# A change to a kernel

A Trainium2 kernel in raw Bass. Each change is traced through the code before it is run; then its result is given, and at the end why.

## The inputs

From the reference program:

~~~python
D_MODEL = 1024
BATCH = 1
SEQ = 256
DEPTH = 2
D_FF = 2816
N_EVEN = (DEPTH + 1) // 2
N_ODD = DEPTH // 2
N_ADA = 9
EPS = 1e-6
NEG_INF = -1e30
Q_BLOCK = 128
CONV_WIDTH = 512
CONV_GROUPS = 8
CONV_TAPS = 3
MLA_HEADS = 8
MLA_NOPE = 64
MLA_ROPE = 32
MLA_V = 64
Q_LORA = 256
KV_LORA = 128
ROPE_THETA = 10000.0
HY_IN = 3 * CONV_WIDTH + Q_LORA + KV_LORA + MLA_ROPE
HY_MIX = CONV_WIDTH + MLA_HEADS * MLA_V
NSA_HEADS = 16
NSA_KV_HEADS = 2
NSA_GROUP = NSA_HEADS // NSA_KV_HEADS
NSA_DK = 64
CMP_BLOCK = 32
CMP_STRIDE = 16
CMP_HID = 128
SLC_BLOCK = 64
N_SEL = 8
WINDOW = 512
FORCE_SCORE = 1e4
NSA_KV_W = 2 * NSA_KV_HEADS * NSA_DK
NSA_IN = NSA_HEADS * NSA_DK + 3 * NSA_KV_W + 3 * NSA_HEADS
N_MIXERS = 2
CONV_WIDTH_2 = 31
N_HEADS = 8
HEAD_DIM = 64
QK_WIDTH = N_HEADS * 2 * HEAD_DIM
V_WIDTH = N_HEADS * 2 * HEAD_DIM
RMS_EPS = 1e-6
SUBLN_EPS = 1e-5
LN_EPS = 1e-5
N_CONV_LAYERS = (DEPTH + 1) // 2
N_ATTN_LAYERS = DEPTH // 2
_drawn_inputs = setup_inputs
def setup_inputs(seed=0):
    out = dict(first_inputs(seed))
    for name, value in second_inputs(seed + 1).items():
        if name != "x":
            out[name + "_2"] = value
    return out
def setup_inputs(seed=0):
    import zlib
    import numpy as np
    out = dict(_drawn_inputs(seed))
    spreads = {}
    factors = {'norm_g': 3.615,
     'hy_q_norm': 8.0,
     'hy_kv_norm': 8.0,
     'nsa_cmp_pe': 21.264,
     'nsa_gate_b': 23.262,
     'attn_lambda_q1_2': 6.694,
     'attn_lambda_q2_2': 3.944,
     'conv_b_pw1_2': 2.667,
     'conv_ln_b_2': 2.809}
    for name, (base, spread) in spreads.items():
        noise = np.random.default_rng([zlib.crc32(name.encode()), seed]).standard_normal(out[name].shape)
        drawn = base * np.exp(spread * noise) if base else spread * noise
        out[name] = __import__('jax').numpy.asarray(drawn.astype(out[name].dtype))
    for name, factor in factors.items():
        out[name] = (out[name] * factor).astype(out[name].dtype)
    return out
~~~

## The kernel

This version passes the check below. Parts that the changes do not touch are left out, as marked.

~~~python
import math
from contextlib import ExitStack
from itertools import groupby
import numpy as np
import concourse.bass as bass
from concourse import mybir
F32 = mybir.dt.float32
F32R = mybir.dt.float32r
BF16 = mybir.dt.bfloat16
I32 = mybir.dt.int32
ALU = mybir.AluOpType
ACT = mybir.ActivationFunctionType
# ... lines 13 to 17 left out
KD = D // P
# ... lines 19 to 21 left out
SLAB = 2048
# ... lines 23 to 36 left out
    at = 0
# ... lines 38 to 66 left out
    def take(self, name, n=1):
        v = self.get(name, 0)
        self[name] = v + n
        return v
def program(nc, x_in, pos_in, vec_in, con_in, ada_in, stream_in, out):
    ctx = ExitStack()
    with ctx:
# ... lines 74 to 85 left out
        hf = sb("hf", [P, KD, T])
# ... lines 87 to 90 left out
        g_hi = sb("g_hi", [P, 2 * T], F32R)
        g_lo = sb("g_lo", [P, 2 * T], F32R)
        z_hi = sb("z_hi", [P, 2 * T], F32R)
        z_lo = sb("z_lo", [P, 2 * T], F32R)
# ... lines 95 to 102 left out
        gate = sb("gate", [P, KD])
# ... lines 104 to 107 left out
        ones = {n: sb(f"ones{n}", [P, P]) for n in (1024, 256, 128)}
# ... lines 109 to 125 left out
        sums = sb("sums", [P, 3, 8])
# ... lines 127 to 131 left out
        Y = ps("Y", [P, KD, T])
# ... lines 133 to 152 left out
        x_new = sem("x_new")
        sq_ready = sem("sq_ready")
        pair_ready = sem("pair_ready")
        y_ready = sem("y_ready")
# ... lines 157 to 194 left out
        yg_ready = sem("yg_ready")
        yg_last = sem("yg_last")
# ... lines 197 to 234 left out
        plan = [("begin",)]
        for n in range(6):
            layer, j = divmod(n, 3)
            plan.append(("norm", n))
            plan.append([("ffn", 2 * layer + j // 2), ("hybrid",) if layer == 0 else ("nsa",)][j == 1])
            plan.append(("add", n))
        plan.append(("final",))
        for n in range(6):
            layer, j = divmod(n, 3)
            plan.append(("norm", 6 + n))
            plan.append([("ffn", 4 + 2 * layer + j // 2), ("conformer",) if layer == 0 else ("diff",)][j == 1])
            plan.append(("add", 6 + n))
        plan.append(("end",))
        NSLAB = sum({"ffn": 3 * NSTEP, "hybrid": 14, "nsa": 16, "conformer": 12, "diff": 16}.get(kind, 0)
                    for kind, *_ in plan)
        SQ_DONE, n_sq = {}, 0
        for kind, *a in plan:
            if kind in ("norm", "final", "conformer") or kind == "add" and a[0] >= 6:
                n_sq += KD
            elif kind == "hybrid":
# ... lines 255 to 260 stand in the diff
        ADA_PE = 2
        WIDE = P
        def ada_chunks(buf):
# ... lines 264 to 273 left out
        DIFF_SLABS = [4 * part + j for j in range(4) for part in range(3)] + [12, 13, 14, 15]
        def score_bank(g, lead):
            b = g % (lead + 1)
            return Y[:, 2 * b:2 * b + 2, :].rearrange("p k t -> p (k t)") if b < 2 else AB[:, 0, :]
        def turn_bank(G):
            return Y[:, 4 + 2 * (G % 2):6 + 2 * (G % 2), :].rearrange("p k t -> p (k t)")
# ... lines 280 to 285 left out
        blocks = [hf[:, 2 * kv:2 * kv + 2, :].rearrange("p k t -> p (k t)")[:, 0:32 * NCMP] for kv in range(2)]
        kcz = small[:, 8:8 + 4 * NCMP].rearrange("p (m n) -> p m n", m=2)
        vblk = [hf[0:4 * NCMP, 6 + g, :] for g in range(2)]
# ... lines 289 to 291 left out
        diff_sums = sums[:, :, :].rearrange("p a b -> p (a b)")[:, 0:16].rearrange("p (s u) -> p s u", s=4)
# ... lines 293 to 299 left out
        def mla_groups():
            gs = []
            for t in range(TT):
                nk, n = (t + 1) * P, (4, 2)[t]
                for h in range(0, 8, n):
                    gs.append(dict(
                        units=[(qT[:, h + u, t * P:(t + 1) * P], kT[:, h + u, 0:nk]) for u in range(n)],
                        mask=(t * P, ident_b[:, :], causal_b[:, :]), nk=nk, room=nk, tiles=t + 1, batch=t, sums=h,
# ... lines 308 to 311 left out
        def nsa_groups():
            gs = []
            def keyed(j, t, branch, tiles):
                g, nk = j // 2, (t + 1) * P
                return dict(
# ... lines 317 to 319 left out
                    batch=4 * j + 2 * t + branch - 1, sums=4 * branch + 2 * (tiles[0] % 2), new=branch == 1,
# ... lines 321 to 323 left out
            for j in range(4):
                g = j // 2
                for t in range(TT):
# ... lines 327 to 329 left out
                    gs.append(dict(
# ... lines 331 to 333 left out
                        batch=4 * j + 2 * t, sums=0, new=False, flat=True, values=("cmp", 0),
# ... lines 335 to 337 left out
        def diff_groups():
            gs = []
            for pair in range(4):
                for t in range(TT):
                    for h in (2 * pair, 2 * pair + 1):
                        gs.append(dict(
                            units=[(qT[:, h, t * P:(t + 1) * P], kz[:, h, m, :],
                                    [(0, slope_b[:, h, :], dist_b[:, t, :])]) for m in range(2)],
                            nk=T, room=T, tiles=TT, batch=2 * pair + t, sums=(h % 2) * 2,
# ... lines 347 to 355 left out
        def y_bank(b):
            return Y[:, 2 * b:2 * b + 2, :].rearrange("p k t -> p (k t)")
        ysq = kT
        def by_token(banks):
            return banks.rearrange("p t (s n) -> p t s n", s=2)
        y_tok = by_token(Y[:, 0:2 * TT, :].rearrange("p (t s) n -> p t (s n)", t=TT))
        ab_tok = by_token(AB[:, :, :])
        def tok(t_):
            return t_[:, :].rearrange("p (t n) -> p t n", t=TT)
        def result_bank(eng, c, n, b):
            last = c["slab"] - c["ahead"] - 1
# ... lines 367 to 374 stand in the diff
        def _(sp):
            c = Count()
            def load(slot, slab, n):
                if not isinstance(n, int) or n:
                    sp.wait_ge(lo_done[slot], n)
                sp.dma_start(raw[slot][:, :], stream_in[bass.ds(slab, 1), :, :].rearrange("a p n -> (a p) n")
                             ).then_inc(raw_in[slot], 16)
# ... lines 382 to 384 left out
            def load_unit(slot, first, part, n):
                if not isinstance(n, int) or n:
                    sp.wait_ge(lo_done[slot], n)
                sp.dma_start(raw[slot][:, :].rearrange("p (s n) -> p s n", s=2),
                             stream_in[bass.ds(first, 2), :, part * SLAB // 2:(part + 1) * SLAB // 2].rearrange(
                                 "s p n -> p s n")).then_inc(raw_in[slot], 16)
            def next_unit(part):
                j = c.take("slab")
                load_unit(j % 3, j - part, part, j // 3)
            def load_ada(buf, q, done):
                if done is not None:
# ... lines 396 to 398 left out
            def begin():
                sp.dma_start(vec[:, :], vec_in).then_inc(vec_loaded, 16)
                load_ada(0, 0, None)
                for n, to in enumerate((kT[:, :, :].rearrange("p k t -> p (k t)"),
# ... lines 403 to 405 left out
                sp.dma_start(hf[:, :, :].rearrange("p k t -> p (k t)")[:, 0:NCON], con_in).then_inc(con_loaded, 16)
# ... lines 407 to 414 left out
            def ffn(f):
                q0, n_ada = ADA_FFN.get(f, (0, 0))
# ... lines 417 to 453 left out
            def end():
                for k in range(0, KD, 2):
                    sp.wait_ge(x_new, c["x_new"] - KD + k + 2)
                    sp.dma_start(out[:, k:k + 2, :], x[:, k:k + 2, :]).then_inc(stored, 16)
                sp.wait_ge(stored, 16 * KD // 2)
            steps = {"begin": begin, "ffn": ffn, "hybrid": hybrid, "nsa": lambda: mixer(NSA_SLABS),
                     "conformer": lambda: mixer(range(12)), "diff": lambda: mixer(DIFF_SLABS), "end": end,
                     "add": lambda n: c.take("x_new", KD), "final": lambda: c.take("x_new", KD)}
            for kind, *a in plan:
                if kind in steps:
                    steps[kind](*a)
        @block.tensor
        def _(pe):
# ... lines 467 to 480 left out
            def begin():
# ... lines 482 to 496 left out
                pe.wait_ge(act_ready, 1)
                pe.wait_ge(ada_in_[0], 16)
                keep_warm(10)
# ... lines 500 to 506 stand in the diff
                w = ada_chunks(0)
                for j in range(PAIR):
# ... lines 509 to 519 left out
            def sums(parts, ones_):
                for i, (done, n, sq) in enumerate(parts):
                    pe.wait_ge(done, n)
                    for t in range(TT):
                        mm = nc.tensor.matmul(M[:, t * WIDE:(t + 1) * WIDE], sq[:, t * P:(t + 1) * P], ones_[:, 0:WIDE],
                                              start=(i == 0 and t == 0), stop=(i == len(parts) - 1),
                                              skip_group_check=True)
                mm.then_inc(stat_ready, 1)
# ... lines 528 to 535 left out
                if fill:
                    keep_warm(fill[1])
            def stat(n_chunks, ones_, base=0):
# ... lines 539 to 551 stand in the diff
                    c.take("sq", KD)
# ... lines 553 to 559 stand in the diff
            def unit(slot):
                return [w[slot][:, :].rearrange("p (s k n) -> p k s n", s=2, k=KD // 2) for w in (hi, lo)]
            def mm3_tok(out_, k, t, w_hi, w_lo, start, stop):
# ... lines 563 to 566 left out
            def up(slot, part):
                w_hi, w_lo = unit(slot)
                for t in range(TT):
                    for kk in range(KD // 2):
                        k = part * KD // 2 + kk
                        mm = mm3_tok(ab_tok[:, t], k, t, w_hi[:, kk], w_lo[:, kk], k == 0, k == KD - 1)
                mm.then_inc(used[slot], 1)
            def first_up():
                c.take("half")
                js = [c.take("slab") for _ in range(2)]
                for part, j in enumerate(js):
                    pe.wait_ge(lo_done[j % 3], j // 3 + 1)
                    w_hi, w_lo = unit(j % 3)
                    for kk in range(KD // 2):
                        k = part * KD // 2 + kk
# ... lines 582 to 587 left out
                        for t in range(TT):
                            for w in (w_hi, w_lo):
                                nc.tensor.matmul(y_tok[:, t], h_hi[:, 0, t * P:(t + 1) * P], w[:, 0], start=w is w_hi,
# ... lines 591 to 603 left out
            def by_chunk(banks):
# ... lines 605 to 607 left out
                for i, (j, bank) in enumerate(zip(js, banks)):
                    s_ = j % 3
                    pe.wait_ge(*((lo_half, half) if i else (lo_done[s_], j // 3 + 1)))
                    for cc in range(2):
                        for w in (hi[s_], lo[s_]):
                            nc.tensor.matmul(bank[:, cc * T:(cc + 1) * T], w[:, cc * P:(cc + 1) * P], h_hi[:, 0, :],
                                             start=(cc == 0 and w is hi[s_]), stop=False, skip_group_check=True)
# ... lines 615 to 619 left out
                for k in range(1, KD):
                    wait_h(k)
                    for i, (j, bank) in enumerate(zip(js, banks)):
# ... lines 623 to 625 left out
                        for cc in range(2):
                            at = k * 2 * P + cc * P
                            mm = mm3(bank[:, cc * T:(cc + 1) * T], hi[s_][:, at:at + P], lo[s_][:, at:at + P],
                                     h_hi[:, k, :], h_lo[:, k, :], False, k == KD - 1,
# ... lines 630 to 645 stand in the diff
                q0, n_ada = ADA_FFN.get(f, (0, 0))
                g0 = c.take("g", NSTEP)
                first_up()
                if f >= 4:
                    sums([(acc_ready, f - 3, rstd)], ones[1024])
                    c.take("stat")
                ring = step_slots(c.take("slab", 3 * NSTEP - 3))
                def step(i, ada, first=False, last=False):
                    pe.wait_ge(lo_done[ring[0][0]], i + (ring[0][1] + 1))
                    up(ring[0][0], 0)
                    if first:
# ... lines 657 to 665 left out
                    down(ring[2][0], first=first, between=behind if last else None)
                    if not last:
                        behind()
                step(1, n_ada > 0, first=True)
                for ada, run in groupby(range(2, NSTEP - 1), lambda i: i <= n_ada):
                    run = list(run)
                    with pe.Fori(run[0], run[-1] + 1) as i:
                        step(i, ada)
                step(NSTEP - 1, NSTEP - 1 <= n_ada, last=True)
# ... lines 675 to 686 stand in the diff
                o = c.take("res")
                old = c.setdefault("hist", [])
                if o >= 2:
# ... lines 690 to 716 left out
            def out_product():
                c.take("h", KD)
                for j in range(4):
                    features([Y[:, 2 * j, :], Y[:, 2 * j + 1, :]], paced=(j == 0))
            def out_product_of(h0):
                parts_of = {}
                def part(j, chunks):
# ... lines 724 to 726 left out
                    for k in chunks:
                        pe.wait_ge(h_ready, h0 + k + 1)
                        for cc in range(2):
                            at = k * 2 * P + cc * P
                            mm = mm3(Y[:, 2 * j + cc, :], w_hi[:, at:at + P], w_lo[:, at:at + P], h_hi[:, k, :],
# ... lines 732 to 734 left out
                return part
# ... lines 736 to 820 left out
            def hybrid():
# ... lines 822 to 834 left out
                s0 = c.take("sq", 3)
                for k in range(3):
                    pe.wait_ge(sq_ready, s0 + k + 1)
# ... lines 838 to 933 left out
            def nsa():
                by_chunk([y_bank(0), y_bank(1)])
                features(halves(result("a")))
                def parts(w, outs, which):
# ... lines 938 to 1029 left out
                part = out_product_of(c["h"])
# ... lines 1031 to 1041 left out
            def conformer():
# ... lines 1043 to 1060 left out
                s0 = c.take("sq", KD)
# ... lines 1062 to 1064 left out
            def diff():
# ... lines 1066 to 1118 left out
                beside = {4 * (pair - 1) + i: make(pair) for pair in range(1, 4)
                          for i, make in enumerate((queries, keys, keys_then_values, values))}
                part = out_product_of(c["h"])
                beside.update({12: lambda: turn_pair(0), 13: lambda: turn_pair(1), 16: lambda: part(0, range(0, 4))})
                attention(diff_groups(), LEAD["diff"], beside)
                part(1, range(0, 4))
                turn_pair(2)
                turn_pair(3)
                for j in range(2):
                    part(j, range(4, KD))
                c.take("h", KD)
                for j in range(2, 4):
                    features([Y[:, 2 * j, :], Y[:, 2 * j + 1, :]])
            steps = {"begin": begin, "norm": norm, "ffn": ffn, "add": add, "final": final, "hybrid": hybrid, "nsa": nsa,
                     "conformer": conformer, "diff": diff}
            for kind, *a in plan:
                if kind in steps:
                    steps[kind](*a)
# ... lines 1137 to 1147 stand in the diff
            for kind, *a in plan:
# ... lines 1149 to 1157 stand in the diff
        def _(act):
            c = Count()
            def link(ins):
# ... lines 1161 to 1163 left out
            def split(slot, n):
                if not isinstance(n, int) or n:
                    act.wait_ge(used[slot], n)
                act.wait_ge(raw_in[slot], n * 16 + 16)
                nc.scalar.activation(hi[slot][:, :], raw[slot][:, :], ACT.Copy).then_inc(hi_done[slot], 1)
            def next_slab():
                if c.get("ahead", 0):
# ... lines 1171 to 1174 left out
            def ahead(n=2):
                n = min(n, NSLAB - c.get("slab", 0))
# ... lines 1177 to 1179 left out
            def begin():
                act.wait_ge(vec_loaded, 16)
                nc.scalar.activation(cact[:, :], v("c", 0, 8), ACT.Silu).then_inc(act_ready, 1)
                act.wait_ge(const_ready, 1)
# ... lines 1184 to 1190 stand in the diff
                act.wait_ge(stat_ready, c.take("stat") + 1)
# ... lines 1192 to 1201 stand in the diff
                nc.scalar.activation(turns_[96:128, :], qT[96:128, 1, :], ACT.Sin, scale=small[96:128, 3:4])
                nc.scalar.activation(turns_[64:96, :], qT[64:96, 3, :], ACT.Sin).then_inc(rope_ready, 1)
            def norm(n):
                c.take("hh", KD)
                if n in DEFERRED:
                    g = pre_gain(n)
                    for k in range(KD):
                        act.wait_ge(x_new, c["x_new"] - KD + k + 1)
                        nc.scalar.activation(h_hi[:, k, :], x[:, k, :], ACT.Copy, scale=g[:, k:k + 1]
                                             ).then_inc(hh_ready, 1)
                        nc.scalar.activation(hf[:, k, :], x[:, k, :], ACT.Square).then_inc(sq_ready, 1)
# ... lines 1213 to 1219 stand in the diff
                    if n < 6:
                        nc.scalar.activation(h_hi[:, k, :], hf[:, k, :], ACT.Identity,
                                             bias=modv(n // 3, 3 * (n % 3), k)).then_inc(hh_ready, 1)
                    else:
                        nc.scalar.activation(h_hi[:, k, :], hf[:, k, :], ACT.Copy).then_inc(hh_ready, 1)
            def g_split(g, to=g_hi):
                act.wait_ge(g_turned, g + 1)
                nc.scalar.activation(to[:, :], N[:, :], ACT.Copy).then_inc(ghi_done, 1)
            def ffn(f):
# ... lines 1229 to 1234 left out
                def silu_of(a, slot, n):
                    act.wait_ge(used[slot], n)
                    if f >= 4:
                        for t in range(TT):
                            ins = nc.scalar.activation(silu[:, t * T:(t + 1) * T], a[:, t], ACT.Silu,
                                                       scale=root[:, t:t + 1])
# ... lines 1241 to 1243 left out
                def step(i, a_, slot_b, n_b, first=False, a=True):
                    if first and f >= 4:
# ... lines 1246 to 1248 left out
                    if not (first and f >= 4):
# ... lines 1250 to 1254 left out
                step(1, y_tok[:, :, A], (j0 - 1) % 3, (j0 - 1) // 3 + 1, first=True)
# ... lines 1256 to 1266 left out
                g_split(g0 + NSTEP - 1, z_hi)
# ... lines 1268 to 1271 left out
                    next_slab()
                c["ahead"] = n_ahead
            def add(n):
# ... lines 1275 to 1281 stand in the diff
                                if b < 3:
                                    split(j % 3, j // 3)
                                else:
                                    c["slab"] = j
                            j = last - 3 + b
# ... lines 1287 to 1307 stand in the diff
                c["base"] = c["slab"] - c["ahead"]
            def ready(j):
                j += c["base"]
# ... lines 1311 to 1322 left out
            def attention(groups, lead, beside=None, evict=None):
                g0 = c.take("grp", len(groups))
                b0 = c.take("batch", groups[-1]["batch"] + 1)
                for s_, gr in enumerate(groups):
# ... lines 1327 to 1333 left out
                    if "new" in gr:
                        if gr["new"] and gr["sums"] == 4 and gr["batch"] >= 4:
                            act.wait_ge(o_read, bt - 3)
                        to_sums = nsums[:, gr["batch"] // 2 % 2, :]
                    elif "maps" in gr:
# ... lines 1339 to 1341 left out
                    else:
                        if gr["sums"] == 0 and bt >= 3:
                            act.wait_ge(o_read, bt - 2)
                        to_sums = sums[:, bt % 3, :]
                    for u in range(gr.get("heads", len(gr["units"]))):
                        at = u * gr["room"]
                        ins = nc.scalar.activation(
                            pr[:, G % 3, at:at + gr["nk"]], score_bank(s_, lead)[:, at:at + gr["nk"]], ACT.Exp,
                            bias=nmax[:, G % 4, u:u + 1], accum_out=to_sums[:, gr["sums"] + u:gr["sums"] + u + 1])
# ... lines 1351 to 1357 left out
            def turn(n_chunks, gain_=None, first=0, own=None):
                for m in range(n_chunks // 2):
                    bk = bank() if own is None else own
                    act.wait_ge(turned, c.take("turned") + 1)
                    for cc in range(2):
                        k = first + 2 * m + cc
                        scale = 1.0 if gain_ is None else gain_
                        nc.scalar.activation(h_hi[:, k, :], halves(bk)[cc], ACT.Copy, scale=scale
                                             ).then_inc(hh_ready, 1)
            def hybrid():
# ... lines 1368 to 1371 left out
                for n, (to, k1) in enumerate(((0, 2), (2, 1))):
# ... lines 1373 to 1376 left out
                    for k in range(k1):
                        nc.scalar.activation(hf[:, to + k, :], vt[:, n, k * T:(k + 1) * T], ACT.Square
                                             ).then_inc(sq_ready, 1)
# ... lines 1380 to 1398 left out
                nc.scalar.activation(z_hi[:, 0:T], hf[:, 3, :], ACT.Copy).then_inc(lat_hi, 1)
# ... lines 1400 to 1438 left out
            def nsa():
# ... lines 1440 to 1453 left out
                for kv in range(2):
                    act.wait_ge(blk_ready, kv + 1)
                    nc.scalar.activation((g_hi, z_hi)[kv][:, 0:32 * NCMP], blocks[kv], ACT.Copy).then_inc(cmp_hi, 1)
# ... lines 1457 to 1471 left out
                nc.scalar.activation(gate_rows, y_bank(2)[0:48, 0:T], ACT.Copy).then_inc(gate_copied, 1)
# ... lines 1473 to 1482 left out
                def queries(j, bk):
                    ready((6, 9, 10, 11)[j])
                    read(nc.scalar.activation(qT[:, 2 * j:2 * j + 2, :].rearrange("p k t -> p (k t)"), bk, ACT.Copy,
                                              scale=0.125))
# ... lines 1487 to 1506 left out
            def conformer():
                def diagonals(k):
                    if k >= 4:
                        act.wait_ge(dw_part, k - 3)
                    for tap in range(taps_dve[k], TAPS):
                        ins = nc.scalar.activation(diagonal(k, tap), ident[:, :], ACT.Copy,
                                                   scale=v("w_dw", tap * KD + k))
# ... lines 1514 to 1528 left out
                for k in range(KD):
                    act.wait_ge(cen_ready, k + 1)
                    nc.scalar.activation(hf[:, k, :], qT[:, k, :], ACT.Square).then_inc(sq_ready, 1)
# ... lines 1532 to 1534 left out
                for k in range(KD + 1):
                    if k < KD:
                        act.wait_ge(ln_u, k + 1)
                        nc.scalar.activation(kT[:, k, :], hf[:, k, :], ACT.Silu, bias=v("ln_b", k)).then_inc(ln_silu, 1)
                    if k:
                        act.wait_ge(ln_silu, k)
                        nc.scalar.activation(h_hi[:, k - 1, :], kT[:, k - 1, :], ACT.Copy).then_inc(hh_ready, 1)
                sqrt_table()
                next_slab()
            def diff():
# ... lines 1545 to 1573 left out
                nc.scalar.activation(small[:, 6:8], bank()[:, 0:2], ACT.Exp, scale=float(P)).then_inc(lam_exp, 1)
# ... lines 1575 to 1602 left out
        def _(dve):
# ... lines 1604 to 1608 left out
            def split(slot, n):
                dve.wait_ge(hi_done[slot], n + 1)
                nc.vector.tensor_tensor(lo[slot][:, :], raw[slot][:, :], hi[slot][:, :].bitcast(F32),
                                        ALU.subtract).then_inc(lo_done[slot], 1)
# ... lines 1613 to 1623 left out
            def low_part(j, part):
                slot, at = j % 3, slice(part * SLAB // 2, (part + 1) * SLAB // 2)
                dve.wait_ge(hi_done[slot], j // 3 + 1)
                nc.vector.tensor_tensor(lo[slot][:, at], raw[slot][:, at], hi[slot][:, at].bitcast(F32), ALU.subtract
                                        ).then_inc(lo_done[slot] if part else lo_half, 1)
# ... lines 1629 to 1648 left out
            def begin():
# ... lines 1650 to 1691 left out
                dve.wait_ge(rstd_ready, c["stat"] - c.get("unspread", 0))
# ... lines 1693 to 1711 left out
            def rsqrt(y, value, t, done=None):
                link(nc.vector.tensor_scalar(y.bitcast(I32), value.bitcast(I32), -0.5, float(0x5f3759df),
                                             ALU.mult, ALU.add))
                for step in range(3):
                    link(nc.vector.tensor_tensor(t, value, y, ALU.mult))
                    link(nc.vector.scalar_tensor_tensor(t, t, -0.5, y, ALU.mult, ALU.mult))
                    last = nc.vector.scalar_tensor_tensor(y, t, 1.5, y, ALU.add, ALU.mult)
                    if step == 2 and done is not None:
                        last.then_inc(done, 1)
                    else:
                        link(last)
            def root_of(eps, scale=None):
# ... lines 1724 to 1728 left out
                for step in range(3):
# ... lines 1730 to 1734 left out
                    last = step == 2 and scale is None
                    for t in range(TT):
                        y = root[:, t:t + 1]
                        dve.wait_ge(dve_link, at + t + 1)
                        nc.vector.scalar_tensor_tensor(y, tmp[:, t:t + 1], 1.5, y, ALU.add, ALU.mult
                                                       ).then_inc(root_ready if last else dve_link, 1)
# ... lines 1741 to 1762 left out
            def rstd_of(eps, scale=None, copy=True):
                root_of(eps, scale)
                dve.wait_ge(rstd_ready, c["stat"] - c.get("unspread", 0))
# ... lines 1766 to 1771 left out
            def square_sum(n):
                dve.wait_ge(sq_ready, SQ_DONE["norm", n])
                for m in (KD // 2, KD // 4):
                    link(nc.vector.tensor_tensor(hf[:, 0:m, :], hf[:, 0:m, :], hf[:, m:2 * m, :], ALU.add))
                nc.vector.tensor_tensor(rstd[:, :], hf[:, 0, :], hf[:, 1, :], ALU.add).then_inc(acc_ready, 1)
            def norm(n):
# ... lines 1778 to 1792 left out
                if n:
                    root_of_sqrt()
                    dve.wait_ge(rstd_ready, c["stat"] - c.get("unspread", 0))
# ... lines 1796 to 1827 left out
            def gate_lo(g, to_hi=g_hi, to_lo=g_lo):
# ... lines 1829 to 1831 left out
            def ffn(f):
                q0, n_ada = ADA_FFN.get(f, (0, 0))
# ... lines 1834 to 1846 left out
                def step(i, b, out_, mac_, a, first=False):
                    if first and f >= 4:
                        split(sb_, i + nb)
                    gated(i + (g0 - 1), b)
                    if not (first and f >= 4):
# ... lines 1852 to 1860 left out
                step(1, y_tok[:, :, B], False, n_ada > 0, True, first=True)
# ... lines 1862 to 1869 left out
                gate_lo(g0 + NSTEP - 1, z_hi, z_lo)
# ... lines 1871 to 1873 left out
                    c["mod"] = q0 + n_ada
            def add(n):
                c.take("x_new", KD)
# ... lines 1877 to 1883 stand in the diff
                            mod_out(c.pop("last_mod"))
                        dve.wait_ge(ada_mod, c["mod"])
                        g_src = modv(n // 3, 3 * (n % 3) + 2, 0, KD)
# ... lines 1887 to 1889 left out
                    ins = nc.vector.tensor_scalar(gate[:, :], g_src, half, None, ALU.mult)
# ... lines 1891 to 1895 left out
                    if n == 7:
                        link(nc.vector.tensor_tensor(gate_bias[:, :], gate[:, :], v("b_pw2", 0, KD), ALU.mult))
                def first_low():
                    if n_ahead:
                        split(j0 % 3, j0 // 3)
                def second_low():
# ... lines 1902 to 1913 stand in the diff
                        else:
                            nc.vector.tensor_scalar(hf[:, k, :], Y[:, k, :], gate[:, k:k + 1],
                                                    gate_bias[:, k:k + 1] if n == 7 else None, ALU.mult,
                                                    *([ALU.add] if n == 7 else [])).then_inc(yg_ready, 1)
                if n % 3 == 1:
                    gates_()
                    out_of(0)
                    first_low()
                    out_of(1)
                    if n < 6:
                        out_of(2)
                    second_low()
                    second_half()
                    if n >= 6:
                        out_of(2)
# ... lines 1929 to 1939 stand in the diff
                if n < 6:
                    return
                root_of_sqrt()
                dve.wait_ge(rstd_ready, c["stat"] - c.get("unspread", 0))
                by_act = n % 3 != 1
                if by_act:
# ... lines 1946 to 1955 stand in the diff
                        j = max(k - 1, 0)
                        dve.wait_ge(dve_link, c["link"] - (1 if 0 < k < KD else 0))
                        nc.vector.tensor_tensor(x[:, j, :], x[:, j, :], hf[:, j, :], ALU.add).then_inc(x_new, 1)
# ... lines 1959 to 1962 left out
            def final():
                c.take("x_new", KD)
                root_of_sqrt()
                dve.wait_ge(rstd_ready, c["stat"] - c.get("unspread", 0))
                for k in range(KD + 1):
                    if k < KD:
                        nc.vector.scalar_tensor_tensor(x[:, k, :], x[:, k, :], v("final_g", k), N[:, 0:T],
                                                       ALU.mult, ALU.mult).then_inc(x_new, 1)
# ... lines 1971 to 1985 left out
            def reciprocals(bt, n):
                link(nc.vector.tensor_scalar(rec[:, 0:n], sums[:, bt % 3, 0:n], 1e-20, None, ALU.max))
                link(nc.vector.reciprocal(rec[:, 0:n], rec[:, 0:n]))
            def combine(G, gr):
                s_ = diff_sums[:, gr["batch"] % 4, gr["sums"]:gr["sums"] + 2]
# ... lines 1991 to 1996 left out
            def attention(groups, lead, batch, beside=None):
# ... lines 1998 to 2000 left out
                for s_ in range(n + lead + 2):
                    if s_ < n:
                        G, gr = g0 + s_, groups[s_]
                        nu = gr.get("heads", len(gr["units"]))
# ... lines 2005 to 2029 left out
            def turn(n_chunks, gain_=None, first=0, own=None):
                for m in range(n_chunks // 2):
                    bk = bank() if own is None else own
                    dve.wait_ge(hh_ready, c["hh"] - KD + first + 2 * m + 2)
# ... lines 2034 to 2042 left out
            def hybrid():
# ... lines 2044 to 2062 left out
                dve.wait_ge(rstd_ready, c["stat"] - c.get("unspread", 0))
# ... lines 2064 to 2078 left out
                nc.vector.tensor_tensor(hf[64:96, 1, :], hf[64:96, 1, :], rstd[64:96, :], ALU.add).then_inc(kr_sum, 1)
# ... lines 2080 to 2234 left out
            def conformer():
# ... lines 2236 to 2247 left out
                def taps(j):
# ... lines 2249 to 2264 left out
                    for k in (j, j + 1):
                        dve.wait_ge(dw_part, 2 * (k // 2) + 2)
                        nc.vector.tensor_tensor(qT[:, k, :], qT[:, k, :], Y[:, k, :], ALU.add).then_inc(dw_done, 1)
# ... lines 2268 to 2279 left out
                dve.wait_ge(rstd_ready, c["stat"] - c.get("unspread", 0))
# ... lines 2281 to 2291 left out
            def diff():
# ... lines 2293 to 2304 left out
                def last_pairs():
                    first = diff_sums[:, :, 0:4:2]
# ... lines 2307 to 2320 left out
                def batch(b_, bt):
# ... lines 2322 to 2328 left out
                    first = diff_sums[:, 2 * pair % 4:2 * pair % 4 + 2, 0:4:2]
# ... lines 2330 to 2377 left out
def all_slabs(i):
    for layer in range(2):
        for half in range(2):
            w13 = i["ff_w13"][layer, half]
            if half:
# ... lines 2383 to 2398 left out
                else:
                    w = i["nsa_w_in"][0]
                    yield from wide(w[:, 0:1024])
                    kc, vc, ks, vs, kw, vw = (w[:, 1024 + n * P:1024 + (n + 1) * P] for n in range(6))
# ... lines 2403 to 2423 left out
def vectors(i):
# ... lines 2425 to 2428 left out
    parts = {
# ... lines 2430 to 2464 left out
~~~

## The check

Each version is built for the chip and then run in the instruction-level simulator with its race detector on. The run must end, and the outputs must be finite and agree with the reference within bounds. A version can fail by a data race, a semaphore race, a deadlock, NaN or inf, wrong values, a read of memory that it has not written, or a refusal by the build. The simulator fills memory that was never written with NaN and refuses most reads of bytes that still belong to an earlier tile.

## Change 1, to the kernel above

~~~diff
--- before.py
+++ after.py
@@ -255,6 +255,21 @@
                 n_sq += 3
             if kind == "norm" or kind == "add" and a[0] >= 6:
                 SQ_DONE[kind, a[0]] = n_sq
+        X_BEFORE, YG_BEFORE, n_x, n_yg = {}, {}, 0, 0
+        for kind, *a in plan:
+            if kind == "add":
+                X_BEFORE[a[0]], YG_BEFORE[a[0]] = n_x, n_yg
+                if a[0] >= 6:
+                    n_yg += KD - (a[0] % 3 != 1)
+            if kind in ("add", "final"):
+                n_x += KD
+        TAIL = ((KD - 2,), (0, 1), (2, 3), (4, 5), (KD - 1,))
+        BANKS = ((0, 1), (2, 3), (4, 5), (6, 7))
+        def tail_first(kind, n=6):
+            return (n % 3 != 1) if kind == "add" else n > 0 and n % 3 != 2
+        def place(kind, n=6):
+            ks = [k for part in (TAIL if tail_first(kind, n) else BANKS) for k in part]
+            return {k: i for i, k in enumerate(ks)}
         ADA_FFN = {0: (4, 10), 1: (16, 10), 2: (26, 8), 3: (34, 2)}
         ADA_MIX = (14, 15)
         ADA_BEGIN = 4
@@ -367,8 +382,8 @@
             if n % 3 == 1:
                 j = last - 3 + b
                 eng.wait_ge(used[j % 3], j // 3 + 1)
-            elif b < 3:
-                eng.wait_ge(y_ready, 3 * (n // 3 * 2 + n % 3 // 2) + b + 1)
+            elif b < len(TAIL) - 1:
+                eng.wait_ge(y_ready, 4 * (n // 3 * 2 + n % 3 // 2) + b + 1)
             else:
                 eng.wait_ge(used[last % 3], last // 3 + 1)
         @block.sync
@@ -500,7 +515,7 @@
                 pe.wait_ge(ada_in_[2], 32)
                 matvec(1, 2)
                 acc_cols(0, 1, ada_acc)
-                tree_sums(hf)
+                tree_sums(hf, "norm", 0)
                 keep_warm(10)
                 acc_cols(2, 2, gf)
                 pe.wait_ge(ada_late[0], 16)
@@ -539,13 +554,15 @@
                 s0 = c.take("sq", n_chunks)
                 sums([(sq_ready, s0 + k + 1, hf[:, base + k, :]) for k in range(n_chunks)], ones_)
                 spread()
-            def tree_sums(sq):
-                s0, p0 = c.take("sq", KD), c.take("pair", 3)
-                sums([(sq_ready, s0 + 5, sq[:, 4, :]), (sq_ready, s0 + 6, sq[:, 5, :]),
-                      (pair_ready, p0 + 3, sq[:, 0, :]), (sq_ready, s0 + 7, sq[:, 6, :]),
-                      (sq_ready, s0 + 8, sq[:, 7, :])], ones[1024])
-            def stat_tree(sq):
-                tree_sums(sq)
+            def tree_sums(sq, kind, n=6):
+                s0, p0, at = c.take("sq", KD), c.take("pair", 3), place(kind, n)
+                parts = [(sq_ready, s0 + at[k] + 1, sq[:, k, :]) for k in (4, 5, 6, 7)]
+                early = 3 if tail_first(kind, n) else 2
+                if early == 3:
+                    parts = [parts[2], parts[0], parts[1], parts[3]]
+                sums(parts[:early] + [(pair_ready, p0 + 3, sq[:, 0, :])] + parts[early:], ones[1024])
+            def stat_tree(sq, kind, n=6):
+                tree_sums(sq, kind, n)
                 spread(fill=(4, 5))
             def norm(n):
                 if n in DEFERRED:
@@ -553,7 +570,7 @@
                 elif n >= 6:
                     stat(KD, ones[1024])
                 elif n:
-                    stat_tree(hf)
+                    stat_tree(hf, "norm", n)
                 c.take("h", KD)
             def wait_h(k):
                 pe.wait_ge(h_ready, c["h"] - KD + k + 1)
@@ -630,16 +647,22 @@
                                      skip_group_check=True)
                         if k == KD - 1:
                             mm.then_inc(used[s_], 1)
-            def down(slot, t_hi=g_hi, t_lo=g_lo, first=False, last=False, between=None):
-                for n in range(KD):
-                    if n == KD // 2 and between:
+            def down(slot, t_hi=g_hi, t_lo=g_lo, first=False, last=None, between=None):
+                for i, n in enumerate(range(KD) if last is None else [k for part in TAIL for k in part]):
+                    if i == KD // 2 and between:
                         between()
+                    if last is not None and n == KD - 1:
+                        if last < 6:
+                            pe.wait_ge(x_new, X_BEFORE[last] + 1)
+                        else:
+                            pe.wait_ge(sq_ready, SQ_DONE["add", last] - KD + 1)
+                            pe.wait_ge(yg_ready, YG_BEFORE[last] + 1)
                     for cc in range(2):
                         at = cc * D + n * P
                         mm = mm3(Y[:, n, :], hi[slot][:, at:at + P], lo[slot][:, at:at + P],
                                  t_hi[:, cc * T:(cc + 1) * T], t_lo[:, cc * T:(cc + 1) * T],
                                  first and n % 2 == 0 and cc == 0, False, skip_group_check=True)
-                    if last and n % 2 and n < KD - 1:
+                    if last is not None and n in (KD - 2, 1, 3, 5):
                         mm.then_inc(y_ready, 1)
                 mm.then_inc(used[slot], 1)
             def ffn(f):
@@ -675,12 +698,12 @@
                 j = c.take("slab")
                 pe.wait_ge(lo_done[j % 3], j // 3 + 1)
                 pe.wait_ge(glo_done, g0 + NSTEP)
-                down(j % 3, z_hi, z_lo, last=True)
+                down(j % 3, z_hi, z_lo, last=f // 2 * 3 + f % 2 * 2)
             def add(n):
                 if n >= 6:
-                    stat_tree(ysq)
+                    stat_tree(ysq, "add", n)
             def final():
-                stat_tree(hf)
+                stat_tree(hf, "final")
             READERS = {"a": read_act, "d": read_dve, "c": cu_done, "y": yc_done, "h": hid_ready, "m": cmp_copied,
                        "g": gate_in, "e": lam_exp}
             def result(*readers):
@@ -1137,11 +1160,11 @@
         @block.gpsimd
         def _(pool):
             c = Count()
-            def tree(sq):
-                s0, p0 = c.take("sq", KD), c.take("pair", 3)
-                pool.wait_ge(sq_ready, s0 + 2)
+            def tree(sq, kind, n=6):
+                s0, p0, at = c.take("sq", KD), c.take("pair", 3), place(kind, n)
+                pool.wait_ge(sq_ready, s0 + at[1] + 1)
                 nc.gpsimd.tensor_tensor(sq[:, 0, :], sq[:, 0, :], sq[:, 1, :], ALU.add).then_inc(pair_ready, 1)
-                pool.wait_ge(sq_ready, s0 + 4)
+                pool.wait_ge(sq_ready, s0 + at[3] + 1)
                 nc.gpsimd.tensor_tensor(sq[:, 2, :], sq[:, 2, :], sq[:, 3, :], ALU.add).then_inc(pair_ready, 1)
                 pool.wait_ge(pair_ready, p0 + 2)
                 nc.gpsimd.tensor_tensor(sq[:, 0, :], sq[:, 0, :], sq[:, 2, :], ALU.add).then_inc(pair_ready, 1)
@@ -1149,9 +1172,9 @@
                 if kind == "conformer" or kind == "norm" and a[0] >= 6:
                     c.take("sq", KD)
                 elif kind in ("norm", "final"):
-                    tree(hf)
+                    tree(hf, kind, *a)
                 elif kind == "add" and a[0] >= 6:
-                    tree(ysq)
+                    tree(ysq, kind, *a)
                 elif kind == "hybrid":
                     c.take("sq", 3)
         @block.scalar
@@ -1184,7 +1207,7 @@
                 sqrt_table()
                 act.wait_ge(x_loaded, 16)
                 act.wait_ge(const_ready, 2)
-                squares()
+                squares("norm", 0)
                 deviation()
                 ahead(2)
             def deviation(eps=eps_):
@@ -1192,10 +1215,10 @@
                 nc.scalar.activation(root[:, :], M[:, 0:TT * WIDE:WIDE], ACT.Abs_reciprocal_sqrt, bias=eps[:, 0:1]).then_inc(sqrt_ready, 1)
             def sqrt_table():
                 nc.scalar.activation(eps_[:, 1:2], eps_[:, 0:1], ACT.Abs_reciprocal_sqrt)
-            def squares():
-                for k in range(KD):
+            def squares(kind, n=6):
+                for k, i in place(kind, n).items():
                     if c.get("x_new"):
-                        act.wait_ge(x_new, c["x_new"] - KD + k + 1)
+                        act.wait_ge(x_new, c["x_new"] - KD + i + 1)
                     nc.scalar.activation(hf[:, k, :], x[:, k, :], ACT.Square).then_inc(sq_ready, 1)
             def rope_tables():
                 act.wait_ge(rope_in, 1)
@@ -1213,7 +1236,7 @@
                     return
                 u0 = c.take("u", KD)
                 if n:
-                    squares()
+                    squares("norm", n)
                     deviation()
                 for k in range(KD):
                     act.wait_ge(u_ready, u0 + k + 1)
@@ -1275,7 +1298,7 @@
                 c.take("x_new", KD)
                 if n >= 6:
                     last = c["slab"] - c["ahead"] - 1
-                    for b in range(KD // 2):
+                    for b, ks in enumerate(TAIL if n % 3 != 1 else BANKS):
                         if n % 3 == 1:
                             if b:
                                 j = c.take("slab")
@@ -1287,21 +1310,19 @@
                             act.wait_ge(used[j % 3], j // 3 + 1)
                         else:
                             result_bank(act, c, n, b)
-                        for k in (2 * b, 2 * b + 1):
+                        for k in ks:
                             bias = v("b_pw2", k) if n == 7 else 0.0
                             nc.scalar.activation(ysq[:, k, :], Y[:, k, :], ACT.Square, bias=bias).then_inc(sq_ready, 1)
                     if n % 3 == 1:
                         c["ahead"] = 2
                     else:
                         act.wait_ge(gate_set, c.take("gate_set") + 1)
-                        for k in (KD - 2, KD - 1):
-                            nc.scalar.activation(hf[:, k, :], Y[:, k, :], ACT.Copy, scale=gate[:, k:k + 1]
-                                                 ).then_inc(yg_last, 1)
+                        k = KD - 1
+                        nc.scalar.activation(hf[:, k, :], Y[:, k, :], ACT.Copy, scale=gate[:, k:k + 1]
+                                             ).then_inc(yg_last, 1)
                     deviation()
             def final():
-                for k in range(KD):
-                    act.wait_ge(x_new, c["x_new"] - KD + k + 1)
-                    nc.scalar.activation(hf[:, k, :], x[:, k, :], ACT.Square).then_inc(sq_ready, 1)
+                squares("final")
                 deviation()
                 c.take("x_new", KD)
             def start_mixer():
@@ -1877,7 +1898,6 @@
                 half = 0.5 if n % 3 != 1 else 1.0
                 j0 = c["slab"]
                 n_ahead = min(2, NSLAB - j0)
-                yg0 = (n - 6) * KD - 2 * c.get("by_act", 0)
                 def gates_():
                     if n < 6:
                         if c.get("last_mod"):
@@ -1902,12 +1922,13 @@
                     if n_ahead:
                         low_part(j0 + 1, 0)
                         c["half_of"] = j0 + 1
+                parts, at = TAIL if n % 3 != 1 else BANKS, place("add", n)
                 def out_of(b):
                     if n < 6:
                         result_bank(dve, c, n, b)
                     else:
-                        dve.wait_ge(sq_ready, SQ_DONE["add", n] - KD + 2 * b + 2)
-                    for k in (2 * b, 2 * b + 1):
+                        dve.wait_ge(sq_ready, SQ_DONE["add", n] - KD + at[parts[b][-1]] + 1)
+                    for k in parts[b]:
                         if n < 6:
                             nc.vector.scalar_tensor_tensor(x[:, k, :], Y[:, k, :], gate[:, k:k + 1], x[:, k, :],
                                                            ALU.mult, ALU.add).then_inc(x_new, 1)
@@ -1929,11 +1950,8 @@
                     out_of(3)
                 else:
                     gates_()
-                    out_of(0)
-                    out_of(1)
-                    out_of(2)
-                    if n < 6:
-                        out_of(3)
+                    for b in range(5 if n < 6 else 4):
+                        out_of(b)
                     second_low()
                 c["slab"] += n_ahead
                 c["ahead"] = n_ahead
@@ -1946,10 +1964,10 @@
                     c.take("by_act")
                 for k in range(KD + 2):
                     if k < KD:
-                        if by_act and k >= KD - 2:
-                            dve.wait_ge(yg_last, 2 * c["by_act"])
+                        if by_act and k == KD - 1:
+                            dve.wait_ge(yg_last, c["by_act"])
                         else:
-                            dve.wait_ge(yg_ready, yg0 + k + 1)
+                            dve.wait_ge(yg_ready, YG_BEFORE[n] + at[k] + 1)
                         nc.vector.tensor_tensor(hf[:, k, :], hf[:, k, :], N[:, 0:T], ALU.mult).then_inc(dve_link, 1)
                         c.take("link")
                     if k == 0 or 2 <= k <= KD:
~~~

### Trace

1. The diff, hunk by hunk.
- Setup: `X_BEFORE`, `YG_BEFORE` count `x_new` and `yg_ready` before each add; `TAIL`, `BANKS`, `tail_first` and `place` give a chunk order.
- `result_bank`: four `y_ready` counts per ffn instead of three.
- PE `begin`, `tree_sums`, `stat_tree`, `norm`: `sq_ready` waits go through `place`.
- PE `down`: the last call writes `Y` in the order 6,0,1,2,3,4,5,7, and waits on `x_new`, or `sq_ready` and `yg_ready`, before chunk 7.
- PE `ffn`, `add`, `final`: pass the add number and kind.
- Pool `tree`: waits through `place`.
- Scalar `squares`, `norm`, `final`: squares in `place` order.
- Scalar `add`: squares of `Y` into `ysq` in `TAIL` order; the gated copy only for chunk 7, one `yg_last`.
- Vector `add`: `yg0` goes; `out_of` walks `parts`; vector now gates chunk 6; `yg_ready` and `yg_last` waits are recounted.

2. Layout. KD is 8 and T is 256, so a chunk of `Y` is 1 KiB a partition and chunks 2b, 2b+1 share bank b. Chunks 6 and 7 share bank 3. `place` in `TAIL` order gives 6→0, 0→1, 1→2, 2→3, 3→4, 4→5, 5→6, 7→7. The Trainium skill, "PSUM — Partial Sum Buffer", states that two engines on one bank and quadrant at once collide even at disjoint columns, reads against reads included. Bank 3 is therefore followed access by access.

3. Counts. The adds n<6 give `X_BEFORE` 0, 8, ..., 40; `final` adds 8, so `X_BEFORE[6]` is 56. `YG_BEFORE` runs 6→0, 7→7, 8→15, 9→22, 10→29, 11→37. Vector raises `yg_ready` for parts 0..3 of `TAIL` (7 chunks) when n%3 != 1 and for 8 chunks otherwise, which matches `KD - (a[0] % 3 != 1)`. `last = f // 2 * 3 + f % 2 * 2` maps f=0,1,2,3,4,7 to 0,2,3,5,6,11, the add that follows each ffn. With f=0, `last` is 0, and every test is written `is not None`, so zero is handled.

4. `y_ready`. The last `down` raises it after chunks 6, 1, 3, 5, four times an ffn, and `used[slot]` after chunk 7. `result_bank` waits for `4 * (n // 3 * 2 + n % 3 // 2) + b + 1`: n=0 gives 1..4, n=2 gives 5..8, n=11 gives 29..32. b=4 waits on `used`. The Trainium skill, "TensorE: Matmul & The Clock Gate", states that matmuls complete in program order, so each count covers its chunks. The last `down` has `first=False`, so no `start` flag moves and the accumulation order per chunk is unchanged.

5. Bank 3 for n<6. Does PE write chunk 7 while vector reads chunk 6? Vector's `out_of(0)` waits `y_ready`, reads `Y[:, 6, :]` and raises `x_new` to `X_BEFORE[n] + 1`. PE holds chunk 7 behind `pe.wait_ge(x_new, X_BEFORE[last] + 1)`. Vector reads chunk 7 after `used`. Can the new wait hang? `gates_()` precedes `out_of(0)` and waits on `ada_mod` and `mod_out`; those bodies are left out. In the passing order `gates_()` already precedes reads of `Y`, and nothing printed ties it to chunk 7.

6. Bank 3 for n=6, 8, 9, 11. The chain: PE writes 6, `y_ready`; scalar squares `Y[:, 6, :]`, the first `sq_ready` of the add; vector waits `SQ_DONE - KD + at[6] + 1`, that same count, then reads chunk 6 and raises `yg_ready` to `YG_BEFORE[n] + 1`; PE waits for both counts, then writes 7; scalar waits `used`, squares chunk 7 and copies it. Vector's read of 6 completes before PE writes 7, so before scalar touches bank 3 again. Vector runs `range(4)` and never reads chunk 7 from PSUM. For banks 0..2 vector waits counts 3, 5, 7, the square of each bank's second chunk, after which scalar is on another bank. No cycle shows: scalar's first square needs only `y_ready`, and `gate_set` comes from vector's `gates_()`.

7. The new write `hf[:, 6, :]` by vector, n≥6. Who last read it? Before an ffn add, `square_sum` on vector reads `hf[:, 4:8]` under `link`, and scalar's square into it precedes that through `sq_ready`. The set `DEFERRED` is left out. The write follows `y_ready` through `sq_ready`, as the writes of chunks 0..5 do. Its reader waits `yg_ready` at `YG_BEFORE[n] + at[6] + 1`; chunk 0 waits +2, chunk 5 waits +7. Chunk 7 waits `yg_last` at `c["by_act"]`: 1, 2, 3, 4, with one increment per such add. Each semaphore has one incrementing engine.

8. `x_new` order against `squares`. Norm n follows add n-1. Adds 0, 2, 3 raise `x_new` in `TAIL` order and precede norms 1, 3, 4; `n > 0 and n % 3 != 2` is true for those. Adds 1, 4 use `BANKS` and precede norms 2, 5, where it is false. `final` follows add 5 and uses the default n=6, giving `TAIL`. Each square waits `c["x_new"] - KD + i + 1` with i the position of k, so it meets its own chunk's increment. Scalar `final` takes `x_new` after `squares`, as before.

9. Does norm 6 and later get the wrong order? `squares("norm", n)` would use `TAIL` for n=6, 7, 9, 10, while `final` and the adds n≥6 raise `x_new` in natural order. The loop is self-consistent only if orders agree: at n=7 chunk 6 would wait for count +1, which is chunk 0. That is a race on `x[:, 6, :]` for any such n outside `DEFERRED`, and PE's `stat(KD, ...)` would also read chunks by natural count. `DEFERRED` returns early with its natural loop. The ffn norms 6, 8, 9, 11 look deferred: `sums([(acc_ready, f - 3, rstd)]` for `f >= 4` consumes `square_sum`, one per ffn. Norms 7 and 10 precede mixers. PE has the branch `elif n >= 6: stat(KD, ones[1024])` after the `DEFERRED` test, and scalar has the `else` copy into `h_hi` for n≥6 on the same path. Both are in the passing code and serve only an n≥6 that is not deferred, which leaves 7 and 10.

10. Norm 7 by hand. `tail_first("norm", 7)` is true. Add 6 on vector ends with `x[:, j, :] + hf[:, j, :]` raising `x_new` for j=0..7 in order. Scalar's first square waits only count +1, j=0, then reads `x[:, 6, :]` and writes `hf[:, 6, :]`. Vector still has to write `x[:, 6, :]` from `hf[:, 6, :]`, and nothing orders the two. Chunks 0..5 wait one count more than needed, and chunk 7 waits +8. PE then waits `s0 + k + 1` for `hf[:, k, :]`: count 1 is the square of chunk 6, so chunk 0 is read unordered against its square. Norm 10 repeats this.

11. Trees. PE waits `at[k] + 1` for chunks 6, 4, 5, then `pair_ready`, then 7; Pool waits `at[1] + 1` and `at[3] + 1`, counts 3 and 5 in `TAIL` order, for pairs (0,1), (2,3). These agree with scalar for norms 1..5, `final` and the adds.

12. Weighing. Steps 4 to 8 and 11 close, bank 3 included. Step 10 leaves scalar's access to `x[:, 6, :]` and `hf[:, 6, :]` at norm 7 unordered against vector's add, on every schedule, provided 7 lies outside `DEFERRED`, which the printed branches indicate. The detector should report this data race before wrong values reach the output.

Verdict before the run: it fails with a data race (chance of passing: 12 in 100).

### Result

The version failed with a data race.

~~~text
RaceCondition: Single-core race (core 0)
WRITE(hf) without proper synchronization with prior op READ(hf) which is PE instruction #7697, but this WRITE is only synchronized with PE instructions through #7691.
Prior Instruction I-5742 :  PE Matmult wait:S[sq_ready]>=76 out=[dt.float32@M_set:[[512, 128], [1, 128]]] in=[dt.float32@ones1024_set:[[128, 128], [1, 128]], dt.float32@hf_set:[[2048, 128], [1, 128]]] start_tensor_calc=True stop_tensor_calc=False tile_size=(128, 128) tile_position=(0, 0) 
Current Instruction I-10246 : ACT Activation wait:S[x_new]>=58 out=[dt.float32@hf_set:[[2048, 128], [1, 256]]] in=[dt.float32@x_set:[[2048, 128], [1, 256]], 0, 1, 0] func=ActivationFunctionType.Square  update:S[sq_ready]++1
~~~

## Trying a fix

Step 10 found it. At norm 7 `s0` is 75, so PE's `sq_ready` 76 admits `hf[:, 0, :]`. ACT's `x_new` 58 is 56 + 1 + 1: chunk 0, squared second. `place` must give norms from 6 on natural order, while `final` keeps `TAIL`.

~~~diff
--- before.py
+++ after.py
@@ -267,5 +267,5 @@
         BANKS = ((0, 1), (2, 3), (4, 5), (6, 7))
         def tail_first(kind, n=6):
-            return (n % 3 != 1) if kind == "add" else n > 0 and n % 3 != 2
+            return (n % 3 != 1) if kind == "add" else kind == "final" or 0 < n < 6 and n % 3 != 2
         def place(kind, n=6):
             ks = [k for part in (TAIL if tail_first(kind, n) else BANKS) for k in part]
~~~

Norms 7 and 10 square in natural order again, matching `stat(KD, ones[1024])` and the `x_new` order of adds 6 and 9. Norms 1, 3, 4, `final` and all adds keep their places, and no count moves. The remaining risk is a fault hidden after norm 7: the later ffn adds repeat add 6's chain with counts that close, but left-out lines around `hf` and `kT` could still hold one. Chance of passing: 88 in 100.

The patched version passed the check.

The run confirms that the patched version passes as a whole; it was not run on a chip. It cures the fault and adds no order beyond what the adds' natural `x_new` order needs. It gives up only chunk 6 first at norms from 6 on. No run tested a hunk alone. The forecast's "Norms 7 and 10" rests, for 10, on the left-out `DEFERRED`.

## Why change 1 failed

The rule comes from the code: a counted wait covers a chunk only if its count reaches that chunk's own increment, or one raised after that chunk, in the order in which the raising engine makes them. Before the change, `for k in range(KD)` in `squares` kept this true for `stat`.

A chip would be harmed too (not run): the Trainium skill, "Trainium Architecture — The Big Picture", states that engines synchronize only through semaphores, so the statistic could sum stale `hf`.

The trace in hindsight. Steps 9 and 10 decided it; step 10 named the reported pair, PE's read of chunk 0 against scalar's square of it.

Step 12 is false in "The detector should report this data race", said of scalar's access to `x[:, 6, :]` and `hf[:, 6, :]` against vector's add. The message names PE's read against scalar's write instead. The chunk 6 race follows from the code but no run shows it; in the patched version that square waits for `x_new` 63, its own chunk's count.

Step 9 inferred `DEFERRED` from branches, its lines being left out: the result settles that norm 7 lies outside it, and says nothing of norm 10. Steps 5 and 7 also rested on left-out lines. Step 11 gives PE's order 6, 4, 5, pair, 7 for all of norms 1 to 5 and the adds. That is false for norms 2 and 5 and adds 7 and 10, where `early` is 2 and the order is 4, 5, pair, 6, 7; the counts agree there too.

To carry over. When a change reorders the increments of a counting semaphore through a predicate on a step number, evaluate the predicate for every step number in the plan. For each one, check against the producer's order that every waiter's count reaches the increment it needs, including waiters such as `stat` that the diff leaves untouched.
